# A change to a kernel

A Trainium2 kernel in Tile for eight cores. Each change is traced through the code before it is run; then its result is given, and at the end why.

## The inputs

From the reference program:

~~~python
D_MODEL = 1024
BATCH = 1
SEQ = 128
DEPTH = 2
DEC_BATCH = 1
DEC_SEQ = 512
PAST_LEN = 128
GRID_W = 64
N_HEADS = 8
HEAD_DIM = 64
W_ATT = N_HEADS * HEAD_DIM
NA_ROWS = 8
NA_COLS = 16
NA_SPAN = 2 * NA_COLS
ROPE_BASE = 10000.0
Q_BLOCK = 128
W_CONV = 512
CONV_K = 31
W_POOL = 512
POOL_WINDOWS = (2, 4, 8, 16)
POOL_GROUP = W_POOL // len(POOL_WINDOWS)
W_SGU = 512
SGU_GROUPS = 4
SGU_GROUP_W = W_SGU // SGU_GROUPS
SGU_CHUNK = 128
N_BRANCH = 4
BRANCH_W = 512
N_EXPERTS = 16
EC_CAPACITY = 2
D_EXPERT = 1024
EPS = 1e-6
NEG_INF = -1e30
IN_SIZES = (W_ATT, W_ATT, W_ATT, 2 * W_CONV, W_POOL, W_SGU, W_SGU, N_BRANCH * D_MODEL)
D_IN = sum(IN_SIZES)
IN_SPLITS = tuple(int(s) for s in np.cumsum(IN_SIZES)[:-1])
kernel_name = "hybrid_diffusion_parallel_mixer_step"
~~~

The reference program's inputs, by name, type and shape, before any split over the cores:

~~~text
x_prompt: bfloat16 [1, 128, 1024]
x_sample: bfloat16 [1, 512, 1024]
cache_k: bfloat16 [1, 2, 8, 128, 64]
cache_v: bfloat16 [1, 2, 8, 128, 64]
c: bfloat16 [1, 1024]
c_ctx: bfloat16 [1024]
w_ada: bfloat16 [2, 1024, 6144]
b_ada: bfloat16 [2, 6144]
norm1_g: bfloat16 [2, 1024]
w_in: bfloat16 [2, 1024, 8192]
rpb: bfloat16 [2, 8, 15, 31]
conv_w: bfloat16 [2, 31, 512]
conv_b: bfloat16 [2, 512]
conv_ln_g: bfloat16 [2, 512]
conv_ln_b: bfloat16 [2, 512]
pool_w: bfloat16 [2, 4, 128, 128]
pool_scale: bfloat16 [2, 512]
sgu_ln_g: bfloat16 [2, 512]
sgu_ln_b: bfloat16 [2, 512]
sgu_w: bfloat16 [2, 4, 128, 128]
sgu_b: bfloat16 [2, 4, 128]
w_branch: bfloat16 [2, 4, 512, 1024]
w_out: bfloat16 [2, 1024, 1024]
norm2_g: bfloat16 [2, 1024]
w_router: bfloat16 [2, 1024, 16]
w1: bfloat16 [2, 16, 1024, 1024]
w3: bfloat16 [2, 16, 1024, 1024]
w2: bfloat16 [2, 16, 1024, 1024]
final_g: bfloat16 [1024]
~~~

## The kernel

This version passes the check below. Parts that the changes do not touch are left out, as marked.

~~~python
from contextlib import ExitStack
import numpy as np
import ml_dtypes
from concourse import mybir, bass
BF = mybir.dt.bfloat16
HF = mybir.dt.float16
F32 = mybir.dt.float32
I32 = mybir.dt.int32
ACT = mybir.ActivationFunctionType
ALU = mybir.AluOpType
AX = mybir.AxisListType
RG = [list(range(8))]
# ... lines 13 to 29 left out
C_I, C_TRI, C_ONE, C_I2, C_PERM, C_BO, C_IOTA, C_VAL, C_NEG, C_OHR = 0, 128, 256, 384, 448, 512, 514, 578, 706, 834
C_OHP = 834 + 1024
C_BF = C_OHP + 256
H_I, H_COS, H_SIN = 0, 128, 640
# ... lines 34 to 104 left out
def kernel(tc, ins, outs):
    nc = tc.nc
    pid = nc.partition_id()
    V, S, P, PE, SY = nc.vector, nc.scalar, nc.gpsimd, nc.tensor, nc.sync
    with ExitStack() as es:
# ... lines 110 to 118 left out
        def big():
            cnt[0] += 1
            return pb.tile([128, 1024], F32, name=f"b{cnt[0]}", tag="b")
        def small(shape=(128, 512), dt=F32):
            cnt[0] += 1
            return pq.tile(list(shape), dt, name=f"s{cnt[0]}", tag="s")
        def at(tag, shape, dt):
            cnt[0] += 1
            return ap.tile(list(shape), dt, name=f"{tag}_{cnt[0]}", tag=tag)
        def wt(tag, shape, dt):
            cnt[0] += 1
            return wk.tile(list(shape), dt, name=f"{tag}_{cnt[0]}", tag=tag)
# ... lines 131 to 134 left out
        TH_ = ct("THT", [128, C_HF], HF)
# ... lines 136 to 139 left out
        TB = ct("TB", [128, C_BF], BF)
# ... lines 141 to 150 left out
        S.dma_start(out=CC[:, 1, :], in_=ins["c_ctx"][:].rearrange("(p k) -> p k", k=8))
        load_ada(0)
        S.dma_start(out=TB[:, 0:C_VAL], in_=TBd[:, 0:C_VAL])
        PK = ct("PK", [32, 128], BF)
        V.memset(PK[:], 0.0)
        S.dma_start(out=PK[0:12, :], in_=ins["b_ada"][:, :].rearrange("l (i p) -> (l i) p", p=128))
        S.dma_start(out=PK[12:20, :], in_=ins["norm1_g"][0].rearrange("(i p) -> i p", p=128))
        S.dma_start(out=TH_[:, 0:128], in_=THd[:, 0:128])
# ... lines 159 to 161 left out
        IB = TB[:, C_I:C_I + 128]
        IH = TH_[:, H_I:H_I + 128]
        ONE = TB[:, C_ONE:C_ONE + 128]
        IF = TF[:, D_I:D_I + 128]
        VEC = ct("VEC", [128, 44], F32)
# ... lines 167 to 194 left out
        def warm(n):
            w = small()
            for i in range(n):
                PE.matmul(w[:], IB, TB[:, 0:512], start=True, stop=True)
        XG = ct("XG", [128, 8, 650], HF)
        OB = ct("OB", [128, 8, 2, 640], HF)
        MG = ct("MG", [128, 8, 640], HF)
        MD = [ct(f"MD{l}", [128, 8, 12], F32) for l in range(2)]
        SCG = ct("SCG", [112, 8, 12], F32)
# ... lines 204 to 209 left out
        XT = ct("XT", [128, 640], F32)
# ... lines 211 to 214 left out
        def bc(dst, src, rep=None, rea=None, acq=None):
            s = cc.sems[semi[0]]
            semi[0] += 1
            if rep:
                inc = cc.remote_dma_broadcast_einops(dst, src, remote_sem=s, repeat=rep)
            else:
                inc = cc.remote_dma_broadcast_einops(dst, src, remote_sem=s, rearrange=rea)
            cc.wait_inc(s, inc, acquire=[dst])
        AG = "R p f -> S p R f"
# ... lines 224 to 227 left out
        V.scalar_tensor_tensor(out=CT_[:], in0=CT_[:], scalar=1.0, in1=CF[:], op0=ALU.add, op1=ALU.mult)
        CS = ct("CS", [128, 8, 4], BF)
        V.tensor_scalar(out=CS[:, :, 0:2], in0=CT_[:].rearrange("p s k -> p k s"), scalar1=0.5, scalar2=None, op0=ALU.mult)
        V.scalar_tensor_tensor(out=CS[:, :, 2:4], in0=CT_[:].rearrange("p s k -> p k s"), scalar=0.5, in1=CS[:, :, 0:2], op0=ALU.mult, op1=ALU.subtract)
# ... lines 232 to 241 left out
        def mods_send(l, pm):
            ms = ct(f"ms{l}", [128, 6, 2], F32)
            pv = pm[:, 0:24].rearrange("p (i s) -> p i s", s=4)
# ... lines 245 to 248 left out
        def mods_self(l):
            mv = MD[l][:].rearrange("p r f -> p (r f)").rearrange("p (j b s) -> p j s b", b=8, s=2)
            tmp = at("AS", [128, 6, 2, 8], F32)
            for s in range(2):
                V.tensor_tensor(out=tmp[:, :, s, :], in0=mv[:, :, s, :], in1=PC[:, 0:8].unsqueeze(1).to_broadcast([128, 6, 8]), op=ALU.mult)
            V.tensor_reduce(out=SELF[l][:], in_=tmp[:], axis=AX.X, op=ALU.add)
            for nn, (jj, col) in enumerate(((1, 20 + l), (4, 22 + l))):
                V.tensor_scalar(out=GS[l][:, nn, :], in0=SELF[l][:, jj, :], scalar1=1.0, scalar2=VEC[:, col:col + 1], op0=ALU.add, op1=ALU.mult)
            V.tensor_scalar(out=SELF[l][:, 2, :], in0=SELF[l][:, 2, :], scalar1=0.5, scalar2=None, op0=ALU.mult)
# ... lines 258 to 269 left out
        def load_expert(nm, l, e, after=None):
# ... lines 271 to 274 left out
        WINT = ct("WINT", [128, 8, 1152], BF)
        WBT = ct("WBT", [128, 2, 8, 128], BF)
        WOT = ct("WOT", [128, 8, 128], BF)
        W = WINT
        WSEG = ((384, 1536), (320, 1536), (64, 2048), (128, 3072), (0, 0), (192, 512), (256, 1024), (448, 3584))
        def load_win(l, which, after=None, pace=True):
# ... lines 281 to 294 left out
        def load_wbo(l, after=None):
# ... lines 296 to 298 left out
        SM = {}
# ... lines 300 to 325 left out
        def prep_pe(l):
# ... lines 327 to 337 left out
            sgt = ct(f"sgt{l}", [128, 128], BF)
# ... lines 339 to 345 left out
        def build17(l):
            tp = SM[l]["tp"]
            for s in range(2):
                P.tensor_tensor(out=W17[:, :, s * 64:s * 64 + 64], in0=tp[:, (1 - s):(1 - s) + 33:2].unsqueeze(2).to_broadcast([128, 17, 64]),
                                in1=TB[:, C_I2:C_I2 + 64].unsqueeze(1).to_broadcast([128, 17, 64]), op=ALU.mult)
        def build_bias(l, V=V):
            lr = SM[l]["lr"]
            for n, off in enumerate((0, -8, -8, -16)):
                lv = lr[:, off + 16:off + 16 + 248]
                lv = bass.AP(tensor=lv.tensor, offset=lv.offset, ap=[lv.ap[0], [31, 8], [1, 32]])
                V.tensor_tensor(out=BIAS[:, n], in0=lv, in1=TB[:, C_VAL + 32 * n:C_VAL + 32 * n + 32].unsqueeze(1).to_broadcast([128, 8, 32]), op=ALU.mult)
                V.tensor_tensor(out=BIAS[:, n], in0=BIAS[:, n], in1=TB[:, C_NEG + 32 * n:C_NEG + 32 * n + 32].unsqueeze(1).to_broadcast([128, 8, 32]), op=ALU.add)
        scr = nc.dram_tensor("rpbpad", [2, 512], BF, kind="Internal")
        ZR = at("XR", [2, 512], BF)
# ... lines 360 to 362 left out
        junk = MG[:, 0:2, :].rearrange("p a b -> p (a b)")[:, 0:1024].bitcast(BF)
        junk2 = MG[:, 2:4, :].rearrange("p a b -> p (a b)")[:, 0:1024].bitcast(BF)
        pm0 = mods_mm(0)
        for i, t in enumerate((4, 1, 3, 0, 2)):
            if i in (0, 2):
                V.scalar_tensor_tensor(out=junk2[:], in0=X0[:, t, :], scalar=1.0, in1=X0[:, t, :], op0=ALU.mult, op1=ALU.mult, accum_out=ss0[:, t:t + 1])
            else:
                S.activation(junk[:], X0[:, t, :], ACT.Square, accum_out=ss0[:, t:t + 1])
# ... lines 371 to 374 left out
        V.tensor_scalar(out=ss0[:], in0=ss0[:], scalar1=1.0 / 1024, scalar2=None, op0=ALU.mult)
        powm(r0[:], ss0[:], EPS)
        load_win(0, 5, after=ms_i, pace=False)
# ... lines 378 to 381 left out
        SY.dma_start(out=TB[:, C_VAL:C_OHR], in_=TBd[:, C_VAL:C_OHR])
        SY.dma_start(out=scr[:, :], in_=ZR[:])
        XO = at("UQ", [128, 5, 128], BF)
        SY.dma_start(out=XO[:, 0:4, :], in_=ins["x_sample"][0, :, bass.ds(pid * 128, 128)].rearrange("(t p) d -> p t d", p=128))
        SY.dma_start(out=XO[:, 4, :], in_=ins["x_prompt"][0, :, bass.ds(pid * 128, 128)])
        load_small(0, 1)
        load_win(0, 1)
        SY.dma_start(out=TB[0:16, C_OHR:C_BF], in_=TBd[0:16, C_OHR:C_BF])
# ... lines 390 to 392 left out
        for t, eng in ((0, V), (4, S), (1, V), (2, V), (3, V)):
            if eng is S:
                S.activation(XN0[:, t, :], X0[:, t, :], ACT.Copy, scale=r0[:, t:t + 1])
            else:
                eng.tensor_scalar(out=XN0[:, t, :], in0=X0[:, t, :], scalar1=r0[:, t:t + 1], scalar2=None, op0=ALU.mult)
        warm(10)
        GS0 = ct("GSL0", [128, 8, 2], F32)
        m1 = MD[0][:].rearrange("p r f -> p (r f)")[:, 16:32].rearrange("p (b s) -> p b s", s=2)
        for s in range(2):
            V.scalar_tensor_tensor(out=GS0[:, :, s], in0=m1[:, :, s], scalar=1.0, in1=VEC[:, 12:20], op0=ALU.add, op1=ALU.mult)
        pa0 = big()
        def first_proj(k):
            PE.matmul(pa0[:, 0:512], W[:, k, 320:448], XG[:, k, 0:512], start=k == 0, stop=k == 7)
            PE.matmul(pa0[:, 512:640], W[:, k, 320:448], XG[:, k, 512:640], start=k == 0, stop=k == 7)
        for k in range(8):
            pt = small((128, 1024), HF)
            for t in range(5):
                PE.transpose(pt[:, 128 * t:128 * t + 128], XN0[:, t, 128 * k:128 * k + 128], IH)
# ... lines 411 to 415 left out
            else:
                S.activation(XG[:, k, 0:512], pt[:, 0:512], ACT.Identity, scale=GS0[:, k, 0:1], bias=mcol(0, 0, k, 0))
                S.activation(XG[:, k, 512:640], pt[:, 512:640], ACT.Identity, scale=GS0[:, k, 1:2], bias=mcol(0, 0, k, 1))
        for k in (5, 6, 7):
            first_proj(k)
        def startup_prep():
# ... lines 422 to 424 left out
            build_bias(0, P)
        load_expert("w1", 0, 0)
        load_expert("w3", 0, 0)
        def ssq_cols(out, x, eng=S):
            sq = at("tz", [128, 640], BF)
            S.activation(sq[:], x, ACT.Square)
            for t in range(5):
                PE.matmul(out[:, t:t + 1], sq[:, 128 * t:128 * t + 128], ONEK[:], start=True, stop=True)
        def hilo(dst, ps):
            d = dst[:, 640:650].bitcast(BF)
            V.tensor_copy(d[:, 0:5], ps[:, 0:5])
            V.tensor_tensor(out=d[:, 5:10], in0=ps[:, 0:5], in1=d[:, 0:5], op=ALU.subtract)
        def sumss(dst):
            t10 = wt("t10", [128, 10], F32)
            V.tensor_reduce(out=t10[:], in_=XG[:, :, 640:650].bitcast(BF).rearrange("p r t -> p t r"), axis=AX.X, op=ALU.add)
            return V.tensor_tensor(out=dst[:], in0=t10[:, 0:5], in1=t10[:, 5:10], op=ALU.add)
        def colbcast(dst, col, rows=128):
            PE.transpose(dst, col.to_broadcast([rows, 128]), IF[0:rows, 0:rows])
        def rstd(src, tag, dt=F32):
            o = at(tag, [128, 5], dt)
            powm(o[:], src[:], EPS)
            return o
        KG = 0.7978845608028654
        SPAN = (0, 8, 24, 32)
        SEG = ((0, 512), (512, 640))
        CT = {"a": (320, 0), "gu": (64, 1), "qg": (0, 2), "kv": (192, 3), "g0": (640, 4), "g1": (768, 5), "g2": (896, 6), "g3": (1024, 7)}
        E1 = {}
        def e1_pe():
            SH = at("SH", [128, 8, 2], HF)
            V.tensor_copy(SH[:], MD[1][:].rearrange("p r f -> p (r f)")[:, 0:16].rearrange("p (b s) -> p b s", s=2))
            pcc = small()
            for (w0, j) in list(CT.values())[:4]:
                for k in range(8):
                    PE.matmul(pcc[:, 2 * j:2 * j + 2], W[:, k, w0:w0 + 128], SH[:, k, :], start=k == 0, stop=k == 7)
            pcr = small()
            for s in range(2):
                for k in range(8):
                    PE.matmul(pcr[:, 64 * s:64 * s + 64], SH[:, k, s:s + 1].to_broadcast([128, 128]), W[:, k, 448:512], start=k == 0, stop=k == 7)
            E1["ps"] = (SH, pcc, pcr)
        def e1_evac():
            SH, pcc, pcr = E1["ps"]
            CCOL = at("CCOL", [128, 8, 2], F32)
            CHALF = at("CHALF", [128, 8, 2], F32)
            V.tensor_copy(CCOL[:, 0:4].rearrange("p j s -> p (j s)"), pcc[:, 0:8])
            V.tensor_scalar(out=CHALF[:, 0:4], in0=CCOL[:, 0:4], scalar1=0.5, scalar2=None, op0=ALU.mult)
            CROW = at("CROW", [128, 2, 64], F32)
            V.tensor_copy(CROW[:].rearrange("p s c -> p (s c)"), pcr[:, 0:128])
            E1["v"] = (SH, CCOL, CHALF, CROW)
        PIECE = ((0, 256), (256, 512), (512, 640))
        TL = {}
        def tail(l, h, t0, t1):
            if h == 0:
                TL["ps"] = [small() for _ in range(1 if l == 0 else 3)]
                TL["sq"] = at("tz", [128, 640], BF)
                TL["x"] = at("cn", [128, 650], HF)
                if l == 1:
                    TL["xf"] = at("XR", [128, 640], F32)
            ps, sq, x_ = TL["ps"][0 if l == 0 else h], TL["sq"], TL["x"]
            ts = range(t0 // 128, t1 // 128)
            S.activation(sq[:, t0:t1], XT[:, t0:t1], ACT.Square)
            if l == 0:
                V.tensor_scalar(out=x_[:, t0:t1], in0=XT[:, t0:t1], scalar1=GS[1][:, 0, h // 2:h // 2 + 1], scalar2=None, op0=ALU.mult)
                for t in ts:
                    PE.matmul(ps[:, t:t + 1], sq[:, 128 * t:128 * t + 128], ONEK[:], start=True, stop=True)
                if h < 2:
                    bc(XG[:, :, t0:t1], x_[:, t0:t1], rep=AG)
                else:
                    hilo(x_, ps)
                    bc(XG[:, :, t0:650], x_[:, t0:650], rep=AG)
                return
            xf = TL["xf"]
            V.tensor_scalar(out=xf[:, t0:t1], in0=XT[:, t0:t1], scalar1=VEC[:, 24:25], scalar2=None, op0=ALU.mult)
            n, o = len(ts), (0, 260, 520)[h]
            ph = big()
            for i, t in enumerate(ts):
                PE.matmul(ps[:, i:i + 1], sq[:, 128 * t:128 * t + 128], ONEK[:], start=True, stop=True)
            for i, t in enumerate(ts):
                PE.transpose(ph[:, 128 * i:128 * i + 128], xf[:, 128 * t:128 * t + 128], IF)
            S.copy(x_[:, o:o + 128 * n], ph[:, 0:128 * n])
            d = x_[:, o + 128 * n:o + 130 * n].bitcast(BF)
            V.tensor_copy(d[:, 0:n], ps[:, 0:n])
            V.tensor_tensor(out=d[:, n:2 * n], in0=ps[:, 0:n], in1=d[:, 0:n], op=ALU.subtract)
            ob = OB[:].rearrange("p r a b -> p r (a b)")
            bc(ob[:, :, 320 * h:320 * h + 130 * n], x_[:, o:o + 130 * n], rep=AG)
        for l in range(2):
            D = SM[l]
            CCOL = CHALF = CROW = rr = None
            if l == 1:
                pre = [big(), big()]
                for (t0, t1) in PIECE:
                    for i, w0 in enumerate((320, 64)):
                        for k in range(8):
                            PE.matmul(pre[i][:, t0:t1], W[:, k, w0:w0 + 128], XG[:, k, t0:t1], start=k == 0, stop=k == 7)
                SH, CCOL, CHALF, CROW = E1["v"]
# ... lines 519 to 529 left out
            def bcast_r():
                pr = small((128, 1024), HF)
                for t in range(5):
                    PE.transpose(pr[:, 128 * t:128 * t + 128], rh[:, t:t + 1].to_broadcast([128, 128]), IH)
                S.copy(R1[:], pr[:, 0:640])
            def proj(name):
                w0, j = CT[name]
                p = big()
                for k in range(8):
                    PE.matmul(p[:, 0:512], W[:, k, w0:w0 + 128], XG[:, k, 0:512], start=k == 0, stop=k == 7)
                    PE.matmul(p[:, 512:640], W[:, k, w0:w0 + 128], XG[:, k, 512:640], start=k == 0, stop=k == 7)
                return p
            def scaled(p):
                if l == 0:
                    return p
                t = wt("pt", [128, 640], HF)
                V.tensor_tensor(out=t[:], in0=p[:, 0:640], in1=R1[:], op=ALU.mult)
                return t
            def segs(step=1, off=0):
                if l == 0:
                    return ((0, slice(off, 640, step), slice(0, 640 // step)),)
                return tuple((s, slice(a + off, b, step), slice(a // step, b // step)) for s, (a, b) in enumerate(SEG))
            def tanh_half(out, src, j, p0=0, p1=128, step=1, off=0):
                for s, i_, o_ in segs(step, off):
                    kw = {} if l == 0 else dict(bias=CHALF[p0:p1, j, s:s + 1])
                    S.activation(out[p0:p1, o_], src[p0:p1, i_], ACT.Tanh, scale=0.5, **kw)
            def addc(eng, out, src, j, p0=0, p1=128, step=1, off=0, mul=None):
                for s, i_, o_ in segs(step, off):
                    o, i = out[p0:p1, o_], src[p0:p1, i_]
                    if l == 0:
                        if eng is S:
                            S.activation(o, i, ACT.Copy, scale=1.0 if mul is None else mul)
                        elif mul is None:
                            V.tensor_copy(o, i)
                        else:
                            V.tensor_scalar(out=o, in0=i, scalar1=mul, scalar2=None, op0=ALU.mult)
                    elif eng is S and mul is None:
                        S.activation(o, i, ACT.Identity, bias=CCOL[p0:p1, j, s:s + 1])
                    elif mul is None:
                        V.tensor_scalar(out=o, in0=i, scalar1=CCOL[p0:p1, j, s:s + 1], scalar2=None, op0=ALU.add)
                    else:
                        V.tensor_scalar(out=o, in0=i, scalar1=CCOL[p0:p1, j, s:s + 1], scalar2=mul, op0=ALU.add, op1=ALU.mult)
            Y = at("Y", [128, 352], HF)
            P.memset(Y[:], 0.0)
            AS = at("AS", [128, 320], HF)
            UQB = at("UT", [128, 640], HF)
            UT, QB = UQB, UQB[0:64, :]
            TH = at("TH", [128, 320], HF)
            GT = at("GT", [128, 4, 640], HF)
            p = pa0 if l == 0 else pre[0]
            pgu = proj("gu") if l == 0 else pre[1]
            if l == 0:
                startup_prep()
            if l == 1:
                bcast_r()
            ZS = MG[:, 0, :].rearrange("p (t c) -> p t c", c=128)
            VS = MG[:, 1, :].bitcast(F32).rearrange("p (t c) -> p t c", c=64)
            VQ = MG[:, 2, :].bitcast(F32).rearrange("p (t c) -> p t c", c=64)
            def tok(t):
                pz = small()
                for k in range(8):
                    PE.matmul(pz[:, 0:192], XG[:, k, 128 * t:128 * t + 128], W[:, k, 448:640], start=k == 0, stop=k == 7)
                if l == 0:
                    V.tensor_copy(VS[:, t, :], pz[:, 0:64])
                    S.copy(ZS[:, t, :], pz[:, 64:192])
                else:
                    V.scalar_tensor_tensor(out=VS[:, t, :], in0=pz[:, 0:64], scalar=rr[:, t:t + 1], in1=CROW[:, t // 4, :], op0=ALU.mult, op1=ALU.add)
                    S.activation(ZS[:, t, :], pz[:, 64:192], ACT.Copy, scale=rr[:, t:t + 1])
            for t in range(3):
                tok(t)
            t_ = scaled(p)
            for hf in range(2):
                addc(S, AS, t_, 0, 64 * hf, 64 * hf + 64, 2, hf)
            t_ = scaled(pgu)
            tanh_half(TH, t_, 1, 0, 64, 2, 0)
            addc(V, UT, t_, 1, 64, 128)
            for t in range(3, 5):
                tok(t)
            S.activation(VQ, VS, ACT.Square)
            t_ = scaled(proj("qg"))
            tanh_half(TH, t_, 2, 64, 128, 2, 1)
            addc(S if l == 0 else V, UQB, t_, 2, 0, 64, mul=0.125)
            V.scalar_tensor_tensor(out=Y[:, 8:264], in0=TH[:, 0:256], scalar=1.0, in1=AS[:, 0:256], op0=ALU.add, op1=ALU.mult)
            V.scalar_tensor_tensor(out=Y[:, 280:344], in0=TH[:, 256:320], scalar=1.0, in1=AS[:, 256:320], op0=ALU.add, op1=ALU.mult)
            V.scalar_tensor_tensor(out=VQ, in0=VQ, scalar=1.0 / 0.044715, in1=VS, op0=ALU.add, op1=ALU.mult)
            S.activation(VQ, VQ, ACT.Tanh, scale=KG * 0.044715)
# ... lines 616 to 693 stand in the diff
                if j > 0:
                    parts.append((j - 1, 0))
                if j < 3:
                    parts.append((j + 1, 1))
# ... lines 698 to 707 stand in the diff
                if n < 4:
                    qr = QR[:, n].rearrange("p r c -> p (r c)")
                    PE.matmul(psc[:, 0:256], qr, KR.rearrange("p (r c) -> p r c", c=64)[:, :, SPAN[n]:SPAN[n] + 32], start=True, stop=False)
                    PE.matmul(psc[:, 0:256], IB, BIAS[:, n].rearrange("p a b -> p (a b)"), start=False, stop=True)
                    PE.matmul(psc[:, 256:384], QP[:, n].rearrange("p r c -> p (r c)"), D["ckt"][:], start=True, stop=True)
                else:
# ... lines 714 to 720 stand in the diff
                nk, pe = st_[n]
                V.reciprocal(SX[:, 10 + n:11 + n], SX[:, 5 + n:6 + n])
                V.tensor_scalar(out=pe[:, 0:nk], in0=pe[:, 0:nk], scalar1=SX[:, 10 + n:11 + n], scalar2=None, op0=ALU.mult)
            def trans(n):
                nk, pe = st_[n]
                ptt = small((128, 1024), HF)
                for kk in range(nk // 128):
                    PE.transpose(ptt[:, 128 * kk:128 * kk + 128], pe[:, 128 * kk:128 * kk + 128], IH)
                PT = at("pt4", [128, 128], HF) if n == 4 else (wt("PT", [128, 384], HF) if n < 2 else MG[:, 4 * (n - 2), 0:384])
                S.copy(PT[:, 0:nk], ptt[:, 0:nk])
                st_[n] = (nk, PT)
            def pv(n):
                nk, PT = st_[n]
                po = small()
                vs = [VP[:, 128 * n:128 * n + 64], VP[:, 128 * n + 64:128 * n + 128], D["cv"][:]] if n < 4 else [VP[:, 512:576]]
                nkk = nk // 128
                for kk in range(nkk):
                    PE.matmul(po[0:64, 0:128], vs[kk], PT[:, 128 * kk:128 * kk + 128], start=kk == 0, stop=kk == nkk - 1)
                if n < 4:
                    ov = OPA[0:64, 0:512].rearrange("p (r n c) -> p n r c", r=8, n=4)[:, n, ::-1, ::-1]
                    V.tensor_copy(ov, po[0:64, 0:128].rearrange("p (r c) -> p r c", c=16))
# ... lines 742 to 749 stand in the diff
            V.tensor_tensor(out=v2[:], in0=s2[:, 0:5], in1=s2[:, 0:5], op=ALU.mult)
            V.tensor_tensor(out=v2[:], in0=s2[:, 5:10], in1=v2[:], op=ALU.subtract)
# ... lines 752 to 776 stand in the diff
            V.tensor_tensor(out=va[:], in0=st[:, 0:6], in1=st[:, 0:6], op=ALU.mult)
# ... lines 778 to 800 stand in the diff
            pAB = big()
            pA, pB = pAB[:, 0:336], pAB[:, 512:848]
            for q, pt in ((0, pA), (1, pB)):
                for ch in range(3):
# ... lines 805 to 837 stand in the diff
            gate_mm(3)
            gate_ev(3)
            MM = at("VP", [128, 640], HF)
            HALF = ((0, 384), (384, 640))
            for h, (t0, t1) in enumerate(HALF):
                n_ = t1 - t0
                if h == 0:
                    blo, bhi = big(), big()
                    pts = ((blo[:, 0:n_], bhi[:, 0:n_]), (blo[:, 512:512 + n_], bhi[:, 512:512 + n_]))
                else:
                    pts = [[small()[:, 0:n_] for _ in range(2)] for _ in range(2)]
                T4 = at("XR", [128, 4, 384], HF)
                hs = slice(t0, t1)
                T = [T4[:, i, 0:n_] for i in range(4)]
                for sl in range(2):
                    for hf in range(2):
                        for r in range(8):
                            if sl == 0 and hf == 0:
                                src = OB[0:64, r, 0, :].rearrange("p (s t) -> p t s", s=2)[:, t0 // 2:t1 // 2, :]
                            else:
                                src = OB[64 * hf:64 * hf + 64, r, sl, hs]
                            mm_ = PE.matmul(pts[sl][hf], WBT[64 * hf:64 * hf + 64, sl, r, :], src, start=r == 0, stop=r == 7)
                    if l == 0 and h == 0 and sl == 1:
                        load_win(1, 2, after=mm_)
                        load_small(1, 0)
                        load_small(1, 1)
                    for hf in range(2):
                        i = 2 * sl + hf
                        V.scalar_tensor_tensor(out=T[i], in0=GT[:, (1, 2, 0, 3)[i], hs], scalar=1.0, in1=pts[sl][hf], op0=ALU.add, op1=ALU.mult)
                    V.tensor_tensor(out=T[2 * sl], in0=T[2 * sl], in1=T[2 * sl + 1], op=ALU.add)
                V.tensor_tensor(out=MM[:, hs], in0=T[0], in1=T[2], op=ALU.add)
                bc(MG[:, :, hs], MM[:, hs], rep=AG)
            psw = small()
            for k in range(8):
                PE.matmul(psw[0:2, 0:16], MD[l][:].rearrange("p r f -> p (r f)")[:, (24 + k) * 2:(24 + k) * 2 + 2], D["wrf"][:, k, :], start=k == 0, stop=k == 7)
            sw = at("sw", [2, 16], F32)
            V.tensor_copy(sw[:], psw[0:2, 0:16])
            warm(8)
            psw2 = small()
            for st_i in range(2):
                PE.matmul(psw2[:, 16 * st_i:16 * st_i + 16], TF[0:2, D_ROW + 128 * st_i:D_ROW + 128 * st_i + 128], sw[:], start=True, stop=True)
            SW = at("SW", [128, 5, 16], F32)
            V.tensor_copy(SW[:, 0:4, :], psw2[:, 0:16].unsqueeze(1).to_broadcast([128, 4, 16]))
            V.tensor_copy(SW[:, 4, :], psw2[:, 16:32])
            XR = at("XR", [128, 640], F32)
            plg = [small(), small()]
            sq = at("tz", [128, 640], BF)
            LP = at("LP", [128, 85], F32)
            HS = at("UQ", [128, 640], HF)
            pm = []
            for h, (t0, t1) in enumerate(HALF):
                pmix = big()
                pm.append(pmix)
                for k in range(8):
                    PE.matmul(pmix[:, 0:t1 - t0], WOT[:, k, :], MG[:, k, t0:t1], start=k == 0, stop=k == 7)
            warm(2)
            for h, (t0, t1) in enumerate(HALF):
                for s, a, b in (((0, 0, 384),) if h == 0 else ((0, 384, 512), (1, 512, 640))):
                    V.scalar_tensor_tensor(out=XT[:, a:b], in0=pm[h][:, a - t0:b - t0], scalar=SELF[l][:, 2, s:s + 1], in1=XT[:, a:b], op0=ALU.mult, op1=ALU.add)
                    S.activation(sq[:, a:b], XT[:, a:b], ACT.Square)
                    V.tensor_scalar(out=XR[:, a:b], in0=XT[:, a:b], scalar1=GS[l][:, 1, s:s + 1], scalar2=None, op0=ALU.mult)
                ts = range(t0 // 128, t1 // 128)
                for t in ts:
                    PE.matmul(plg[h][:, 16 * t:16 * t + 16], XR[:, 128 * t:128 * t + 128], D["wrf"][:, 8, :], start=True, stop=True)
                for t in ts:
                    PE.matmul(plg[h][:, 80 + t:81 + t], sq[:, 128 * t:128 * t + 128], ONEK[:], start=True, stop=True)
            for h, (t0, t1) in enumerate(HALF):
# ... lines 905 to 907 left out
            bc(LGG[:], LP[:], rep=AG)
            ph = big()
            for t in range(5):
                PE.transpose(ph[:, 128 * t:128 * t + 128], XR[:, 128 * t:128 * t + 128], IF)
            S.copy(HS[:], ph[:, 0:640])
            bc(XG[:, :, 0:640], HS[:], rep=AG)
            if l == 0:
                mods(1)
                warm(10)
            else:
                warm(14)
# ... lines 919 to 927 left out
            V.tensor_tensor(out=lz, in0=lz, in1=lm[:].unsqueeze(2).to_broadcast([128, 5, 16]), op=ALU.subtract)
# ... lines 929 to 942 left out
            for e in (0, 1):
                pbr[e] = big()
                for t in range(5):
                    colbcast(pbr[e][:, 128 * t:128 * t + 128], AF[:, t, e:e + 1])
            warm(8)
            for t, eng in ((0, V), (1, P), (2, P), (3, S)):
                hv = H2[:, :, t, :]
                if eng is S:
                    S.activation(hv, hv, ACT.Copy, scale=r2[:, t:t + 1])
                else:
                    eng.tensor_scalar(out=hv, in0=hv, scalar1=r2[:, t:t + 1], scalar2=None, op0=ALU.mult)
            for t in range(5):
# ... lines 955 to 957 left out
                jk2 = at("XR", [128, 512], BF)
                S.activation(jk2[:, 0:b - a], pbr[1][:, a:b], ACT.Sign, bias=AN[:, t:t + 1], accum_out=CN[:, t, 1:2])
            for t in (4,):
                hv = H2[:, :, t, :]
                S.activation(hv, hv, ACT.Copy, scale=r2[:, t:t + 1])
            V.tensor_tensor(out=MK[:].rearrange("p t e -> p (t e)"), in0=CN[:].rearrange("p t e -> p (t e)"), in1=TF[:, D_THR:D_THR + 10], op=ALU.is_lt)
            psl = small()
            mkf = MK[:].rearrange("p t e -> p (t e)")
            PE.matmul(psl[:, 0:10], TB[:, C_TRI:C_TRI + 128], mkf, start=True, stop=False)
            PE.matmul(psl[:, 2:8], ONE, mkf[:, 0:6], start=False, stop=False)
            PE.matmul(psl[:, 4:8], ONE, mkf[:, 0:4], start=False, stop=False)
            PE.matmul(psl[:, 6:8], ONE, mkf[:, 0:2], start=False, stop=True)
            warm(5)
            SLt = at("SLt", [128, 10], F32)
            V.scalar_tensor_tensor(out=SLt[:], in0=psl[:, 0:10], scalar=-200.0, in1=mkf, op0=ALU.add, op1=ALU.mult)
            bc(SLG[:], SLt[:], rep=AG)
            SEL = at("OP", [128, 5, 2, 64], BF)
            sel_i = V.tensor_tensor(out=SEL[:].rearrange("p t e s -> p (t e) s"), in0=TB[:, C_IOTA:C_IOTA + 64].unsqueeze(1).to_broadcast([128, 10, 64]),
                                    in1=SLt[:].unsqueeze(2).to_broadcast([128, 10, 64]), op=ALU.is_equal)
            XS = at("GT", [128, 8, 2, 80], HF)
            mv = MD[l][:].rearrange("p r f -> p (r f)")[:, 48:64].rearrange("p (b s) -> p b s", s=2)
            for g in range(4):
                pv_ = small()[:].rearrange("p (r c) -> p r c", c=256)
# ... lines 981 to 985 left out
                for s, (c0, n, o) in enumerate(((0, 64, 0), (128, 16, 64))):
# ... lines 987 to 993 left out
            ST = MG[:, :, 0:512]
            SP = MG[0:32, :, 512:640]
            def sel_t(g, eng=V):
                pr_ = big()
                for i in range(2):
                    r = 2 * g + i
                    PE.matmul(pr_[:, 512 * i:512 * i + 512], TB[0:16, C_OHR + 128 * r:C_OHR + 128 * r + 128], SLT[:, 0:512], start=True, stop=True)
                V.tensor_scalar(out=ST[:, 2 * g:2 * g + 2, :], in0=pr_[:].rearrange("p (r t) -> p r t", t=512), scalar1=TF[:, D_M64:D_M64 + 1], scalar2=None, op0=ALU.is_equal)
            def sel_p():
                pr2 = big()
                for r in range(8):
                    PE.matmul(pr2[0:32, 128 * r:128 * r + 128], TB[0:16, C_OHP + 32 * r:C_OHP + 32 * r + 32], SLT[:, 512:640], start=True, stop=True)
                V.tensor_scalar(out=SP, in0=pr2[0:32, :].rearrange("p (r t) -> p r t", t=128), scalar1=TF[0:32, D_M16:D_M16 + 1], scalar2=None, op0=ALU.is_equal)
            def up(e, extra=()):
                W1, W3 = EW["w1", l, e], EW["w3", l, e]
                G = wt("G", [128, 8, 80], HF)
                extra = list(extra)
                for half in range(2):
                    pa_, pb_ = small(), small()
# ... lines 1013 to 1019 left out
                    ta = wt("ta", [128, 320], F32)
                    S.activation(ta[:], pa_[:, 0:320], ACT.Tanh, scale=0.5)
# ... lines 1022 to 1024 left out
            def down(e):
                W2, G = EW["w2", l, e], GG[e]
                YS = wt("YS", [80, 8, 128], HF)
                yv = YS[:].rearrange("p s f -> p (s f)")
                for half in range(2):
                    py = small()
# ... lines 1031 to 1034 left out
                    else:
                        S.activation(yv[:, 512:1024], py[0:80, 0:512], ACT.Copy, scale=GV[0:80, e:e + 1])
                bc(YL[64 * e:64 * e + 64], YS[0:64], rea="R p S f -> S p R f")
                bc(YP[16 * e:16 * e + 16], YS[64:80], rea="R p S f -> S p R f")
# ... lines 1039 to 1043 left out
            V.tensor_tensor(out=AH[:, :, 1], in0=afv, in1=AH[:, :, 0], op=ALU.subtract)
            up(0)
            GV = at("GV", [128, 2], F32)
            pga = small()
# ... lines 1048 to 1051 left out
            psT, psT2 = small(), small()
# ... lines 1053 to 1055 left out
            S.copy(SLT[:, 0:512], psT[0:16, :])
            S.copy(SLT[:, 512:640], psT2[0:16, 0:128])
# ... lines 1058 to 1061 left out
            if l == 0:
                mods_self(1)
# ... lines 1064 to 1070 left out
            warm(9)
            pcs = []
            for h, (t0, t1) in enumerate(PIECE):
                pcb = small()
# ... lines 1075 to 1080 left out
            for h, (t0, t1) in enumerate(PIECE):
                if l == 0 and h == 2:
                    e1_pe()
                V.scalar_tensor_tensor(out=XT[:, t0:t1], in0=pcs[h][:, 0:t1 - t0], scalar=SELF[l][:, 5, h // 2:h // 2 + 1], in1=XT[:, t0:t1], op0=ALU.mult, op1=ALU.add)
# ... lines 1085 to 1088 left out
        ob = OB[:].rearrange("p r a b -> p r (a b)")
# ... lines 1090 to 1097 left out
        def emit(h):
            t0, t1 = PIECE[h]
            for t in range(t0 // 128, t1 // 128):
                o = 320 * h + 128 * t - t0
                V.tensor_scalar(out=FO[:, t, :].rearrange("p (r d) -> p r d", d=128), in0=ob[:, :, o:o + 128], scalar1=rr[:, t:t + 1], scalar2=None, op0=ALU.mult)
                dst = outs[0][0] if t == 4 else outs[1][0, 128 * t:128 * t + 128, :]
                SY.dma_start(out=dst, in_=FO[:, t, :])
# ... lines 1105 to 1110 left out
~~~

## The check

Each version is built for the chip and then run in the instruction-level simulator with its race detector on. The run must end, and the outputs must be finite and agree with the reference within bounds. A version can fail by a data race, a semaphore race, a deadlock, NaN or inf, wrong values, a read of memory that it has not written, or a refusal by the build. The simulator fills memory that was never written with NaN and refuses most reads of bytes that still belong to an earlier tile. Tile gives a tile its slot at its first write; tiles of one tag take their slots in the order in which the code first writes them, while other ready work may be reordered; a deadlock over slots is found when the kernel is built.

## Change 1, to the kernel above

~~~diff
--- before.py
+++ after.py
@@ -616,78 +616,52 @@
             UQ = at("XR", [128, 640], F32)
             u = UT[64:128, :]
             uq = UQ[64:128, :]
-            S.activation(uq, u, ACT.Square)
-            V.scalar_tensor_tensor(out=uq, in0=uq, scalar=1.0 / 0.044715, in1=u, op0=ALU.add, op1=ALU.mult)
             KB = MG[:, 4, :]
-            t_ = scaled(proj("kv"))
-            addc(S if l == 0 else V, KB, t_, 3)
+            pkv = proj("kv")
+            KR = MG[0:64, 5, 0:512]
+            QR = MG[0:64, 6, 0:512].rearrange("p (n r c) -> p n r c", r=8, c=16)
+            QP = MG[0:64, 7, 0:512].rearrange("p (n r c) -> p n r c", r=8, c=16)
             VK = MG[:, 5:7, 0:512].rearrange("p a (b c) -> p a b c", c=256)
-            vv = KB[64:128, 0:512].rearrange("p (r c) -> p r c", c=64)
-            for n in range(4):
-                P.tensor_copy(VK[64:128, n // 2, n % 2].rearrange("p (r c) -> p r c", c=32), vv[:, :, SPAN[n]:SPAN[n] + 32])
-            S.activation(uq, uq, ACT.Tanh, scale=KG * 0.044715)
+            def unperm(tl):
+                return tl.rearrange("p n r c -> p r n c")[:, ::-1, :, ::-1]
+            shq = "p (r n c) -> p r n c"
             V.scalar_tensor_tensor(out=VS, in0=VQ, scalar=1.0, in1=VS, op0=ALU.add, op1=ALU.mult)
             SV = at("SV", [128, 10], F32)
             S.activation(VQ, VS, ACT.Square)
             V.tensor_reduce(out=SV[:, 0:5], in_=VS, axis=AX.X, op=ALU.add)
-            V.scalar_tensor_tensor(out=u, in0=uq, scalar=1.0, in1=u, op0=ALU.add, op1=ALU.mult)
+            S.copy(unperm(QP), QB[:, 0:512].rearrange(shq, r=8, n=4))
+            t_ = scaled(pkv)
+            addc(S if l == 0 else V, KB, t_, 3)
+            S.activation(uq, u, ACT.Square)
             V.tensor_reduce(out=SV[:, 5:10], in_=VQ, axis=AX.X, op=ALU.add)
             V.tensor_scalar(out=SV[:], in0=SV[:], scalar1=1.0 / 512, scalar2=None, op0=ALU.mult)
             bc(SVG[:], SV[:], rep=AG)
+            vv = KB[64:128, 0:512].rearrange("p (r c) -> p r c", c=64)
+            for n in range(4):
+                P.tensor_copy(VK[64:128, n // 2, n % 2].rearrange("p (r c) -> p r c", c=32), vv[:, :, SPAN[n]:SPAN[n] + 32])
             pc = small()
+            pk, pqq = small(), small()
             for m in range(17):
+                if m == 9:
+                    PE.matmul(pqq[0:64, :], TB[0:64, C_PERM:C_PERM + 64], QB[:, 0:512], start=True, stop=True)
+                    PE.matmul(pk[0:64, :], TB[0:64, C_PERM:C_PERM + 64], KB[0:64, 0:512], start=True, stop=True)
                 PE.matmul(pc[:, 0:336], W17[:, m, :], Y[:, m:m + 336], start=m == 0, stop=m == 16)
             YC = at("YC", [128, 2, 336], HF)
             cb = VEC[:, 32 + l:33 + l]
             S.activation(YC[:, 0, :], pc[:, 0:336], ACT.Identity, bias=cb)
             S.activation(YC[:, 1, :].bitcast(BF), pc[:, 0:336], ACT.Square, bias=cb)
-            pk = small()
-            PE.matmul(pk[0:64, :], TB[0:64, C_PERM:C_PERM + 64], KB[0:64, 0:512], start=True, stop=True)
-            pqq = small()
-            PE.matmul(pqq[0:64, :], TB[0:64, C_PERM:C_PERM + 64], QB[:, 0:512], start=True, stop=True)
-            if l == 0:
-                mods_self(0)
-                px = small((128, 1024), BF)
-                for t in range(5):
-                    PE.transpose(px[:, 128 * t:128 * t + 128], XO[:, t, :], IB)
-                S.copy(XT[:], px[:, 0:640])
-            else:
-                pcg = small()
-                for (w0, j) in list(CT.values())[4:]:
-                    for k in range(8):
-                        PE.matmul(pcg[:, 2 * j:2 * j + 2], W[:, k, w0:w0 + 128], SH[:, k, :], start=k == 0, stop=k == 7)
-                V.tensor_scalar(out=CHALF[:, 4:8].rearrange("p j s -> p (j s)"), in0=pcg[:, 8:16], scalar1=0.5, scalar2=None, op0=ALU.mult)
-            pst = small()
-            for q in range(2):
-                for ch in range(3):
-                    o = q * 6 + ch * 2
-                    PE.matmul(pst[0:112, o:o + 2], (YC[:, 0, :] if q == 0 else YC[:, 1, :].bitcast(BF))[:, 112 * ch:112 * ch + 112], TB[:, C_BO:C_BO + 2], start=True, stop=True)
-            SC = at("SC", [112, 12], F32)
-            V.tensor_copy(SC[:], pst[0:112, 0:12])
-            bc(SCG[:], SC[:], rep=AG)
-            KR = MG[0:64, 5, 0:512]
-            QR = MG[0:64, 6, 0:512].rearrange("p (n r c) -> p n r c", r=8, c=16)
-            QP = MG[0:64, 7, 0:512].rearrange("p (n r c) -> p n r c", r=8, c=16)
-            def unperm(tl):
-                return tl.rearrange("p n r c -> p r n c")[:, ::-1, :, ::-1]
-            shq = "p (r n c) -> p r n c"
             COS, SIN = TH_[0:64, H_COS:H_COS + 512], TH_[0:64, H_SIN:H_SIN + 512]
-            S.copy(unperm(QP), QB[:, 0:512].rearrange(shq, r=8, n=4))
-            for src, ps_, dst in ((KB[0:64, 0:512], pk, None), (QB[:, 0:512], pqq, QR)):
+            def rotary(src, ps_, dst):
                 ta = at("acc", [64, 512], HF)
-                tb_ = at("XR", [64, 512], HF)
+                tb_ = at("cn", [64, 512], HF)
                 V.tensor_tensor(out=ta[:], in0=src, in1=COS, op=ALU.mult)
                 V.tensor_tensor(out=tb_[:], in0=ps_[0:64, :], in1=SIN, op=ALU.mult)
                 if dst is None:
                     V.tensor_tensor(out=KR, in0=ta[:], in1=tb_[:], op=ALU.add)
                 else:
                     V.tensor_tensor(out=unperm(QR), in0=ta[:].rearrange(shq, r=8, n=4), in1=tb_[:].rearrange(shq, r=8, n=4), op=ALU.add)
-            gt_ = {}
-            def gate_mm(n):
-                gt_[n] = proj(f"g{n}")
-            def gate_ev(n):
-                tanh_half(GT[:, n, :], scaled(gt_[n]), 4 + n)
-            gate_mm(0)
+            rotary(QB[:, 0:512], pqq, QR)
+            rotary(KB[0:64, 0:512], pk, None)
             pd = big()
             for j in range(4):
                 parts = [(j, 2 if j == 0 else (4 if j == 3 else 3))]
@@ -698,10 +672,45 @@
                 for n_, (i, bsel) in enumerate(parts):
                     PE.matmul(pd[:, 128 * j:128 * j + 128], ZS[:, i, :], BD[:, 128 * bsel:128 * bsel + 128], start=n_ == 0, stop=n_ == len(parts) - 1)
             PE.matmul(pd[:, 512:640], ZS[:, 4, :], BD[:, 640:768], start=True, stop=True)
+            DT = MG[:, 3, :]
+            pvt = small((128, 1024), HF)
+            PE.transpose(pvt[:, 512:576], KB[64:128, 512:640], IH[64:128, 64:128])
+            PE.transpose(pvt[:, 576:640], KB[0:64, 512:640], IH[0:64, 0:64])
+            for n in range(4):
+                for ch in range(2):
+                    g = n * 2 + ch
+                    PE.transpose(pvt[:, 64 * g:64 * g + 64], VK[64:128, n // 2, n % 2, 128 * ch:128 * ch + 128], IH[64:128, 64:128])
+            pst = small()
+            for q in range(2):
+                for ch in range(3):
+                    o = q * 6 + ch * 2
+                    PE.matmul(pst[0:112, o:o + 2], (YC[:, 0, :] if q == 0 else YC[:, 1, :].bitcast(BF))[:, 112 * ch:112 * ch + 112], TB[:, C_BO:C_BO + 2], start=True, stop=True)
+            SC = at("SC", [112, 12], F32)
+            V.tensor_copy(SC[:], pst[0:112, 0:12])
+            bc(SCG[:], SC[:], rep=AG)
+            S.copy(DT[:], pd[:, 0:640])
+            VP = at("VP", [128, 640], HF)
+            S.copy(VP[:, 0:576], pvt[:, 0:576])
+            KV = at("KV", [128, 128], BF)
+            V.tensor_copy(KV[:, 0:64], pvt[:, 512:576])
+            V.tensor_copy(KV[:, 64:128], pvt[:, 576:640])
             if l == 0:
-                gate_ev(0)
-            DT = MG[:, 3, :]
-            S.copy(DT[:], pd[:, 0:640])
+                mods_self(0)
+                px = small((128, 1024), BF)
+                for t in range(5):
+                    PE.transpose(px[:, 128 * t:128 * t + 128], XO[:, t, :], IB)
+                V.tensor_copy(XT[:], px[:, 0:640])
+            else:
+                pcg = small()
+                for (w0, j) in list(CT.values())[4:]:
+                    for k in range(8):
+                        PE.matmul(pcg[:, 2 * j:2 * j + 2], W[:, k, w0:w0 + 128], SH[:, k, :], start=k == 0, stop=k == 7)
+                V.tensor_scalar(out=CHALF[:, 4:8].rearrange("p j s -> p (j s)"), in0=pcg[:, 8:16], scalar1=0.5, scalar2=None, op0=ALU.mult)
+            gt_ = {}
+            def gate_mm(n):
+                gt_[n] = proj(f"g{n}")
+            def gate_ev(n):
+                tanh_half(GT[:, n, :], scaled(gt_[n]), 4 + n)
             st_ = {}
             def score(n):
                 psc = small()
@@ -714,7 +723,7 @@
                     PE.matmul(psc[:, 0:128], QB[:, 512:640], KB[0:64, 512:640], start=True, stop=True)
                 nk = 384 if n < 4 else 128
                 V.tensor_reduce(out=SX[:, n:n + 1], in_=psc[:, 0:nk], axis=AX.X, op=ALU.max, negate=True)
-                pe = at("pe4", [128, 128], HF) if n == 4 else (wt("pe", [128, 384], HF) if n < 2 else PE2[:, n - 2, :])
+                pe = at(("pe0", "pe1", "tz", "UQ", "pe4")[n], [128, nk], HF)
                 S.activation(pe[:, 0:nk], psc[:, 0:nk], ACT.Exp, bias=SX[:, n:n + 1], accum_out=SX[:, 5 + n:6 + n])
                 st_[n] = (nk, pe)
             def probs(n):
@@ -742,8 +751,17 @@
                 else:
                     V.tensor_copy(OPA[0:64, 512:640], po[0:64, 0:128])
             SX = at("SX", [128, 15], F32)
-            PE2 = at("XR", [128, 2, 384], HF)
             OPA = at("OP", [128, 640], HF)
+            score(4)
+            score(0)
+            score(1)
+            score(2)
+            score(3)
+            pp = big()
+            PE.matmul(pp[64:128, 0:512], D["pw"][:], DT[:, 0:512], start=True, stop=True)
+            PE.matmul(pp[64:128, 512:640], D["pw"][:], DT[:, 512:640], start=True, stop=True)
+            gate_mm(0)
+            S.activation(OPA[64:128, :], pp[64:128, 0:640], ACT.Copy, scale=VEC[64:128, 38 + l:39 + l])
             s2 = at("s2", [128, 10], F32)
             V.tensor_reduce(out=s2[:], in_=SVG[:].rearrange("p r f -> p f r"), axis=AX.X, op=ALU.add)
             v2 = at("v2", [128, 5], F32)
@@ -752,25 +770,8 @@
             rv = at("rv", [128, 5], F32)
             powm(rv[:], v2[:], 4 * EPS)
             nm = at("nm", [128, 5], F32)
-            P.tensor_tensor(out=nm[:], in0=s2[:, 0:5], in1=rv[:], op=ALU.mult)
-            score(4)
-            pvt = small((128, 1024), HF)
-            for n in range(4):
-                for ch in range(2):
-                    g = n * 2 + ch
-                    PE.transpose(pvt[:, 64 * g:64 * g + 64], VK[64:128, n // 2, n % 2, 128 * ch:128 * ch + 128], IH[64:128, 64:128])
-            PE.transpose(pvt[:, 512:576], KB[64:128, 512:640], IH[64:128, 64:128])
-            pkt = small((128, 1024), HF)
-            PE.transpose(pkt[:, 0:64], KB[0:64, 512:640], IH[0:64, 0:64])
-            score(0)
-            score(1)
-            if l == 1:
-                gate_ev(0)
-            VP = at("VP", [128, 640], HF)
-            S.copy(VP[:, 0:576], pvt[:, 0:576])
-            KV = at("KV", [128, 128], BF)
-            V.tensor_copy(KV[:, 0:64], pvt[:, 512:576])
-            V.tensor_copy(KV[:, 64:128], pkt[:, 0:64])
+            V.tensor_scalar(out=s2[:, 5:10], in0=s2[:, 0:5], scalar1=-1.0, scalar2=None, op0=ALU.mult)
+            P.tensor_tensor(out=nm[:], in0=s2[:, 5:10], in1=rv[:], op=ALU.mult)
             st = at("st", [112, 12], F32)
             V.tensor_reduce(out=st[:], in_=SCG[:].rearrange("p r f -> p f r"), axis=AX.X, op=ALU.add)
             va = at("va", [112, 6], F32)
@@ -778,23 +779,20 @@
             V.tensor_tensor(out=va[:], in0=st[:, 6:12], in1=va[:], op=ALU.subtract)
             rsf = at("rsf", [112, 6], F32)
             powm(rsf[:], va[:], EPS)
-            VH = MG[:, 2, :].rearrange("p (t b c) -> p t b c", b=2, c=64)[:, :, 0, :]
-            for t in range(5):
-                P.tensor_scalar(out=VH[:, t, :], in0=VS[:, t, :], scalar1=rv[:, t:t + 1], scalar2=nm[:, t:t + 1], op0=ALU.mult, op1=ALU.subtract)
-            pp = big()
-            PE.matmul(pp[64:128, 0:512], D["pw"][:], DT[:, 0:512], start=True, stop=True)
-            PE.matmul(pp[64:128, 512:640], D["pw"][:], DT[:, 512:640], start=True, stop=True)
-            score(2)
-            score(3)
-            gate_mm(1)
-            S.activation(OPA[64:128, :], pp[64:128, 0:640], ACT.Copy, scale=VEC[64:128, 38 + l:39 + l])
             bc(OB[64:128, :, 0, :], OPA[64:128, :], rep=AG)
             bc(KVG[:], KV[:], rep=AG)
             for n in (4, 0, 1, 2, 3):
                 probs(n)
+            VH = MG[:, 2, :].rearrange("p (t b c) -> p t b c", b=2, c=64)[:, :, 0, :]
+            for t in range(5):
+                S.activation(VH[:, t, :], VS[:, t, :], ACT.Identity, scale=rv[:, t:t + 1], bias=nm[:, t:t + 1])
             rs = at("rs", [112, 12], HF)
             V.tensor_copy(rs[:, 0:6], rsf[:])
             V.tensor_tensor(out=rs[:, 6:12], in0=rsf[:], in1=st[:, 0:6], op=ALU.mult)
+            for n in (4, 0, 1, 2, 3):
+                trans(n)
+            V.scalar_tensor_tensor(out=uq, in0=uq, scalar=1.0 / 0.044715, in1=u, op0=ALU.add, op1=ALU.mult)
+            S.activation(uq, uq, ACT.Tanh, scale=KG * 0.044715)
             VG = at("VG", [128, 5, 64], HF)
             V.tensor_tensor(out=VG[:], in0=VH, in1=D["rows"][:, 0:1, :].to_broadcast([128, 5, 64]), op=ALU.mult)
             V.tensor_tensor(out=VG[:], in0=VG[:], in1=D["rows"][:, 1:2, :].to_broadcast([128, 5, 64]), op=ALU.add)
@@ -805,33 +803,32 @@
                     for s_ in range(2):
                         j = 6 * q + 2 * ch + s_
                         PE.matmul(pt[64 * s_:64 * s_ + 64, 112 * ch:112 * ch + 112], rs[:, j:j + 1].to_broadcast([112, 64]), IH[0:112, 0:112], start=True, stop=True)
-            for n in (4, 0, 1, 2):
-                trans(n)
+            for n in (4, 0, 1, 2, 3):
+                pv(n)
+            gate_ev(0)
+            bc(OB[0:64, :, 1, :], OPA[0:64, :], rep=AG)
+            V.scalar_tensor_tensor(out=u, in0=uq, scalar=1.0, in1=u, op0=ALU.add, op1=ALU.mult)
+            pmx = [small(), small()]
+            for t in range(5):
+                dst = pmx[t // 4][64:128, 128 * (t % 4):128 * (t % 4) + 128]
+                PE.matmul(dst, VG[:, t, :], D["sgt"][:], start=True, stop=False)
+                PE.matmul(dst, ONE[0:1, 0:64], D["sgb"][:], start=False, stop=True)
+            gate_mm(1)
+            OS = at("UQ", [128, 640], HF)
+            for i, (a, b) in enumerate(SEG):
+                V.scalar_tensor_tensor(out=OS[64:128, a:b], in0=UT[64:128, a:b], scalar=0.5, in1=pmx[i][64:128, 0:b - a], op0=ALU.mult, op1=ALU.mult)
+            bc(OB[64:128, :, 1, :], OS[64:128, :], rep=AG)
             cn = at("cn", [128, 336], F32)
             V.tensor_tensor(out=cn[:], in0=YC[:, 0, :], in1=pA, op=ALU.mult)
             V.tensor_tensor(out=cn[:], in0=cn[:], in1=pB, op=ALU.subtract)
             V.tensor_scalar(out=cn[:], in0=cn[:], scalar1=VEC[:, 40 + l:41 + l], scalar2=VEC[:, 42 + l:43 + l], op0=ALU.mult, op1=ALU.add)
             tz = at("tz", [128, 336], F32)
             S.activation(tz[:], cn[:], ACT.Tanh)
-            trans(3)
-            pmx = [small(), small()]
-            for t in range(5):
-                dst = pmx[t // 4][64:128, 128 * (t % 4):128 * (t % 4) + 128]
-                PE.matmul(dst, VG[:, t, :], D["sgt"][:], start=True, stop=False)
-                PE.matmul(dst, ONE[0:1, 0:64], D["sgb"][:], start=False, stop=True)
-            OS = at("UQ", [128, 640], HF)
-            for i, (a, b) in enumerate(SEG):
-                V.scalar_tensor_tensor(out=OS[64:128, a:b], in0=UT[64:128, a:b], scalar=0.5, in1=pmx[i][64:128, 0:b - a], op0=ALU.mult, op1=ALU.mult)
-            bc(OB[64:128, :, 1, :], OS[64:128, :], rep=AG)
             OC = at("OC", [128, 320], HF)
             V.scalar_tensor_tensor(out=OC[:, 0:256], in0=tz[:, 0:256], scalar=1.0, in1=cn[:, 0:256], op0=ALU.add, op1=ALU.mult)
             V.scalar_tensor_tensor(out=OC[:, 256:320], in0=tz[:, 272:336], scalar=1.0, in1=cn[:, 272:336], op0=ALU.add, op1=ALU.mult)
             for s in range(2):
                 bc(OB[0:64, :, 0, 320 * s:320 * s + 320], OC[64 * s:64 * s + 64, :], rep=AG)
-            warm(3)
-            for n in (4, 0, 1, 2, 3):
-                pv(n)
-            bc(OB[0:64, :, 1, :], OPA[0:64, :], rep=AG)
             gate_ev(1)
             gate_mm(2)
             gate_ev(2)
~~~

### Trace

1. The diff, hunk by hunk.
   - Hunk 1: `uq` Square moves later, and its cubic and tanh leave this place. `pkv = proj("kv")` stands early. The views KR, QR, QP and the `S.copy(unperm(QP)...)` move up. `pk, pqq` (tag "s") are written inside the `m` loop at `m == 9`. The rotary becomes a function, with `tb_` on tag "cn" instead of "XR". The gate functions, `pst` and the XT block move down.
   - Hunk 2: the V and K transposes come before the scores; `pkt` is gone and the K transpose goes to `pvt[:, 576:640]`. XT is copied by V. The SCG broadcast moves.
   - Hunk 3: `pe` takes tags pe0, pe1, tz, UQ, pe4.
   - Hunk 4: PE2 goes; the scores run 4, 0, 1, 2, 3; `pp` and `gate_mm(0)` follow.
   - Hunk 5: `nm` gets its sign from V. The old transposes, scores and gate go.
   - Hunk 6: VH is made by S with Identity; all `trans` calls and the `uq` cubic and tanh land here.
   - Hunk 7: `pv`, OPA's broadcast, `u`, `pmx`, `gate_mm(1)`, OS, then the conv tail; `warm(3)` goes.

2. Does the longer life of `UQ` on tag "XR" meet another tile? Its last read is now `V.scalar_tensor_tensor(out=u, in0=uq...)` after the `pv` loop. The former users between, `tb_` and `PE2`, have left the tag. The next first write is `T4 = at("XR", ...)`, later in the code and not needed by `u`. Closed.

3. Tag "cn": layer 0's `tail` uses [128, 650] HF as a broadcast source, 1300 bytes. Then come `tb_` for Q, `tb_` for K (1024 bytes each) and `cn` [128, 336] F32 (1344 bytes). Each `tb_` is last read by its own add. The order of first writes has no cycle.

4. Tags "tz" and "UQ" for `pe` with n = 2, 3. "UQ" holds XO in layer 0; its last reads are the five `px` transposes, before `score(3)`. pe3 is last read in `trans(3)`, before OS. pe2 is last read in `trans(2)`, before `tz`. In layer 1 the earlier holders are TL's `sq` and HS, both used up before. Each tile is 384 * 2 = 768 bytes, under the 1280 or more that these tags already hold. Closed.

5. MG regions. VK writes partitions 64:128 of rows 5 and 6; KR and QR write partitions 0:64. QP is row 7. PT for n = 2 is `MG[:, 0, 0:384]`, whose ZS was last read by `pd`; n = 3 is `MG[:, 4, 0:384]`, and `score(4)` reads KB only in 512:640. `QB` is written by `addc` before the moved QP copy. VH overwrites VQ after SV's reduce read it. Can a peer's broadcast into MG arrive early? A peer's MM needs OB from every core, and OPA, OS and OC come after these MG reads. Closed.

6. The sign of VH. Before: `VS*rv - s2*rv`. After: `s2[:, 5:10]` becomes -s2, `nm = -s2*rv`, and Identity gives `rv*VS + nm`, the same value. `v2` read the old `s2[:, 5:10]` before the overwrite. Closed.

7. Big PSUM tiles. Each is 1024 fp32, two banks; `blo, bhi = big(), big()` shows at least two slots. `pd` is released by the DT copy, `pp` by the OPA activation. Gate 0 holds a slot until `gate_ev(0)`, which stands before `gate_mm(1)`; `pAB` holds the other until `cn`. Gate 1 takes gate 0's slot, and `gate_ev(1)` follows the last `pAB` read. No cycle at two slots.

8. Small tiles. The first writes run pc (m = 0), pqq and pk (m = 9), pvt, pst, then px or pcg, then five `psc`. Half one of the MM loop needs four at once, so four slots exist. pst then needs a slot that an earlier small tile frees, such as pc's, which the two YC activations release; they need nothing later. Closed.

9. Broadcasts: the order of `bc` calls changes (OPA's lower half now before OS and OC), but `semi[0]` gives each call its own semaphore and every core runs the same order. Thresholds come from each call's own `inc`.

10. Now the merged transposes. The lines are
   `PE.transpose(pvt[:, 512:576], KB[64:128, 512:640], IH[64:128, 64:128])`
   `PE.transpose(pvt[:, 576:640], KB[0:64, 512:640], IH[0:64, 0:64])`
   then eight transposes from `VK[64:128, ...]`. The tile is `small((128, 1024), HF)`: 1024 * 2 = 2048 bytes, exactly one bank. The two column ranges are bytes 1024:1152 and 1152:1280 of that one bank, on all 128 output partitions.

11. Which part of the array does each use? The Trainium skill's page on TensorE says that the row position comes from the start partition of the operands. The first has 64 rows starting at partition 64, the second 64 rows starting at 0; the eight VK ones start at 64 again. So row tiles 64, 0, 64 and so on, with disjoint row groups that run at the same time, starting about 4 ns apart.

12. Does anything order them? Both are on TensorE and write disjoint columns, with only KB and the identity `IH` as input; neither waits on the other. The VK transposes need the P copies, which may space the second from the third, but nothing stands between the first and the second. The Trainium skill's page on PSUM says that different row tiles may not write the same bank at the same time, that software must keep them apart, and that two such writes in one bank and quadrant raise a collision. In-order matmul starts and completions do not keep the streaming of the two from overlapping. Tile gives two TensorE instructions only queue order, which does not suffice across row tiles.

13. Did the old code have the pair? The old K transpose wrote `pkt`, its own small tile and so another bank; all ten writes of `pvt` then came from row 64. The merge removed that separation. By comparison the MM loop puts hf = 0 in `blo` and hf = 1 in `bhi`. In `psc` and `pmx` the matmuls all start at row 0 and share row groups, so they are no such pair.

14. Remaining places: `pqq` and `pk` both start at row 0 in separate tiles; `pt` uses K = 112 from row 0 with column positions 0 and 64, one row position. `V.tensor_copy(XT, px)` is a legal PSUM read. `KV[:, 64:128]` now reads `pvt[:, 576:640]`, which the new transpose writes first.

15. Weighing: slots, tags, values and broadcasts close. The pair in `pvt` is adjacent in both layers on every core, with disjoint row groups and one bank. It is expected to be reported as a PSUM bank conflict before any value is compared.

Verdict before the run: it fails with a data race (chance of passing: 17 in 100).

### Result

The version failed with a data race.

~~~text
concourse.bass_interp.WorkerRaceCondition: Worker process crashed during simulation: 1 (exit code 1), 2 (exit code 1), 3 (exit code 1), 4 (exit code 1), 5 (exit code 1), 6 (exit code 1), 7 (exit code 1), 8 (exit code 1)
Worker 1 raised bass_rust.PsumBankConflict: PSUM bank conflict (core 0): PE WRITE(s41_639) and the earlier PE WRITE(s41_639) both use PSUM bank 7, partitions 0-31, and nothing orders them: the earlier instruction is PE instruction #478 and engine PE is only synchronized with PE instructions through #416. PSUM collision: two Tensor Engine matmuls from different row tiles (stationary operands at SBUF partitions 64 and 0, tiling mode 64x128) write the same PSUM bank quadrant (partitions 0-127 and 0-127) without ordering. The PE array runs different row tiles of one tiling mode concurrently; on tr [cut]
Prior Instruction I-640 :  PE Matmult out=[dt.float16@s41_639_set+512:[[1024, 128], [1, 64]]] in=[dt.float16@THT_121_set+73792:[[1152, 64], [1, 64]], dt.float16@MG_155_set+330752:[[5120, 64], [1, 128]]] start_tensor_calc=True stop_tensor_calc=True is_transpose=True tile_size=(64, 128) tile_position=(64, 0) ldweights=False  layer=timed_kernel
Current Instruction I-641 :  PE Matmult out=[dt.float16@s41_639_set+576:[[1024, 128], [1, 64]]] in=[dt.float16@THT_121_set:[[1152, 64], [1, 64]], dt.float16@MG_155_set+3072:[[5120, 64], [1, 128]]] start_tensor_calc=True stop_tensor_calc=True is_transpose=True tile_size=(64, 128) tile_position=(0, 0) ldweights=False  layer=timed_kernel
Prior Instruction Traceback:
File "kernel.py", line 677, in kernel
PE.transpose(pvt[:, 512:576], KB[64:128, 512:640], IH[64:128, 64:128])
~~~

## Trying a fix

Steps 10 to 12 found this: I-640 (row tile 64) and I-641 (row tile 0) both write `s41_639`, which is `pvt`, in PSUM bank 7, unordered. The K transpose needs its own PSUM tile; the eight VK transposes share row tile 64 with I-640 and may stay.

~~~diff
--- before.py
+++ after.py
@@ -676,5 +676,6 @@
             pvt = small((128, 1024), HF)
             PE.transpose(pvt[:, 512:576], KB[64:128, 512:640], IH[64:128, 64:128])
-            PE.transpose(pvt[:, 576:640], KB[0:64, 512:640], IH[0:64, 0:64])
+            pkt = small((128, 1024), HF)
+            PE.transpose(pkt[:, 0:64], KB[0:64, 512:640], IH[0:64, 0:64])
             for n in range(4):
                 for ch in range(2):
@@ -694,5 +695,5 @@
             KV = at("KV", [128, 128], BF)
             V.tensor_copy(KV[:, 0:64], pvt[:, 512:576])
-            V.tensor_copy(KV[:, 64:128], pvt[:, 576:640])
+            V.tensor_copy(KV[:, 64:128], pkt[:, 0:64])
             if l == 0:
                 mods_self(0)
~~~

`pvt` is left with row tile 64 only, and `pkt` with row tile 0 in another bank. The new risk is one more small tile. At four slots `pkt` and `pst` take whichever slots come free first, among them `pc`'s after the YC activations, `pqq`'s after the Q rotary and `pk`'s after the K rotary; `pvt` and `pkt` are both released by copies that stand before the scores. No cycle appears. Later changes such as the VH sign or the MG reuse could still hide a second fault, though the trace closes them. Chance of passing: 85 in 100.

The patched version passed the check.

The run confirms that moving the K transpose to `pkt` removes the conflict and that no other fault shows in the simulator; the patched version was not run on a chip. The patch cures the fault and adds no order between the two transposes. It gives up the merge, one small part of the change, for one more small tile. The printed lines show no other such pair. The forecast's four slots are a premise: the pool lines are left out.

## Why change 1 failed

The deciding rule is in the Trainium skill's PSUM page: different row tiles may not write one bank at the same time, and software must keep them apart. Disjoint columns do not help. Before the change, `pkt` was a live tile of its own beside `pvt`, and two live tiles never share a bank.

A chip is exposed too: the skill reports collision error 1004, or silently wrong sums, measured for such matmul writes. This exact transpose pair on a chip: not run.

The trace in hindsight. The verdict before the run was right, by the real cause. Steps 10 to 13 decided it. Step 13 miscounts: the old `pvt` had nine writes, eight from VK and one from KB, not ten; all nine came from row 64, so its conclusion stands. Step 8's "needs four at once" is false: at `h == 1` the code reads the two `sl == 0` tiles into `T` before it first writes the two `sl == 1` tiles, and a tile takes its slot at its first write, so that loop does not show four slots. Step 7's slot count is inferred from `blo, bhi`; the pool lines are left out. The patched version keeps the rest of the reordering, so the doubts over tags "cn", "tz", "UQ" and "XR", the sign of `nm` and the PSUM slots close in the check. The trace named no second fault.

To carry over. When a change merges TensorE outputs into one PSUM tile, compare the start partitions of the operands: writes from different row tiles of one tiling mode into one bank and quadrant conflict unless something orders them, even with disjoint columns.
